# Tidying helper signatures and the signal table in the GLA section of a hand-synchronised GLA/GDN trunk kernel

A Trainium2 kernel in raw Bass, reviewed for correctness before it was run.

## The reference

~~~python
import math
import jax, jax.numpy as jnp
from jax import lax
import numpy as np
D_MODEL = 1024
BATCH = 1
SEQ = 512
DEPTH = 2
DEC_BATCH = 8
DEC_SEQ = 16
PAST_LEN = 1024
CHUNK = 64
N_MIXERS = 2
N_GLA_LAYERS = (DEPTH + 1) // 2
N_GDN_LAYERS = DEPTH // 2
DEEPNORM_ALPHA = (2.0 * DEPTH) ** 0.25
DEEPNORM_BETA = (8.0 * DEPTH) ** -0.25
LN_EPS = 1e-5
RMS_EPS = 1e-6
L2_EPS = 1e-6
FFN_RES = 0.5
GLA_HEADS = 4
GLA_DK = D_MODEL // 2 // GLA_HEADS
GLA_DV = D_MODEL // GLA_HEADS
GLA_GATE_RANK = 16
GLA_GATE_TAU = 16.0
GLA_QK_W = GLA_HEADS * GLA_DK
GLA_V_W = GLA_HEADS * GLA_DV
GLA_IN = 2 * GLA_QK_W + 2 * GLA_V_W
GDN_HEAD_DIM = 128
GDN_QK_HEADS = D_MODEL // GDN_HEAD_DIM
GDN_V_HEADS = 2 * GDN_QK_HEADS
GDN_KEY_W = GDN_QK_HEADS * GDN_HEAD_DIM
GDN_VAL_W = GDN_V_HEADS * GDN_HEAD_DIM
GDN_CONV = 4
GDN_CONV_DIM = 2 * GDN_KEY_W + GDN_VAL_W
GDN_IN = GDN_CONV_DIM + GDN_VAL_W + 2 * GDN_V_HEADS
D_FF = ((8 * D_MODEL // 3 + 127) // 128) * 128
kernel_name = 'hybrid_gla_gdn_macaron_stream_step'
def layer_norm(x, g, b):
    xf = x.astype(jnp.float32)
    mu = jnp.mean(xf, -1, keepdims=True)
    var = jnp.mean(jnp.square(xf - mu), -1, keepdims=True)
    return ((xf - mu) * lax.rsqrt(var + LN_EPS) * g + b).astype(x.dtype)
def rms_norm(x, g):
    xf = x.astype(jnp.float32)
    return xf * lax.rsqrt(jnp.mean(xf * xf, -1, keepdims=True) + RMS_EPS) * g
def l2_norm(x):
    xf = x.astype(jnp.float32)
    return xf * lax.rsqrt(jnp.sum(xf * xf, -1, keepdims=True) + L2_EPS)
def swiglu_ffn(x, w_gu, w_d):
    gate, up = jnp.split(x @ w_gu, 2, axis=-1)
    return (jax.nn.silu(gate) * up) @ w_d
def to_chunks(a, chunk):
    b, t = a.shape[:2]
    a = a.reshape((b, t // chunk, chunk) + a.shape[2:])
    return jnp.moveaxis(a, (1, 3), (0, 2))
def from_chunks(a):
    a = jnp.moveaxis(a, (0, 2), (1, 3))
    b, n, c, h, d = a.shape
    return a.reshape(b, n * c, h, d)
def gla_recurrence(q, k, v, log_a, s0, chunk):
    mask = jnp.tril(jnp.ones((chunk, chunk), bool))
    def step(s, inp):
        qc, kc, vc, gc = inp
        bcum = jnp.cumsum(gc, axis=2)
        b_last = bcum[:, :, -1:, :]
        q_dec = qc * jnp.exp(bcum)
        k_inv = kc * jnp.exp(-bcum)
        att = jnp.where(mask, jnp.einsum('bhid,bhjd->bhij', q_dec, k_inv), 0.0)
        o = jnp.einsum('bhij,bhjv->bhiv', att, vc) + jnp.einsum('bhid,bhdv->bhiv', q_dec, s)
        k_end = kc * jnp.exp(b_last - bcum)
        s = jnp.exp(b_last[:, :, 0, :])[..., None] * s + jnp.einsum('bhjd,bhjv->bhdv', k_end, vc)
        return s, o
    f32 = jnp.float32
    xs = (to_chunks(q.astype(f32), chunk), to_chunks(k.astype(f32), chunk),
          to_chunks(v.astype(f32), chunk), to_chunks(log_a.astype(f32), chunk))
    s, o = lax.scan(step, s0.astype(f32), xs)
    return from_chunks(o), s
def gated_delta_recurrence(q, k, v, g, beta, s0, chunk):
    dk = q.shape[-1]
    tril_incl = jnp.tril(jnp.ones((chunk, chunk), bool))
    strict = jnp.tril(jnp.ones((chunk, chunk), bool), -1)
    eye = jnp.eye(chunk, dtype=jnp.float32)
    def step(s, inp):
        qc, kc, vc, gc, bc = inp
        gcum = jnp.cumsum(gc, axis=-1)
        diff = gcum[..., :, None] - gcum[..., None, :]
        decay = jnp.where(tril_incl, jnp.exp(jnp.where(tril_incl, diff, 0.0)), 0.0)
        kb = kc * bc[..., None]
        m = jnp.where(strict, jnp.einsum('bhid,bhjd->bhij', kb, kc) * decay, 0.0)
        rhs = jnp.concatenate([kb * jnp.exp(gcum)[..., None], vc * bc[..., None]], axis=-1)
        sol = lax.linalg.triangular_solve(eye + m, rhs, left_side=True, lower=True, unit_diagonal=True)
        w, u = sol[..., :dk], sol[..., dk:]
        v_new = u - jnp.einsum('bhid,bhdv->bhiv', w, s)
        att = jnp.einsum('bhid,bhjd->bhij', qc, kc) * decay
        o = (jnp.einsum('bhid,bhdv->bhiv', qc * jnp.exp(gcum)[..., None], s)
             + jnp.einsum('bhij,bhjv->bhiv', att, v_new))
        g_last = gcum[..., -1]
        k_end = kc * jnp.exp(g_last[..., None] - gcum)[..., None]
        s = jnp.exp(g_last)[..., None, None] * s + jnp.einsum('bhjd,bhjv->bhdv', k_end, v_new)
        return s, o
    f32 = jnp.float32
    xs = (to_chunks(q.astype(f32), chunk), to_chunks(k.astype(f32), chunk), to_chunks(v.astype(f32), chunk),
          to_chunks(g.astype(f32), chunk), to_chunks(beta.astype(f32), chunk))
    s, o = lax.scan(step, s0.astype(f32), xs)
    return from_chunks(o), s
def gla_mixer(x, s0, w_in, w_a1, w_a2, b_a, norm_g, w_o, chunk):
    b, t, _ = x.shape
    q, k, v, r = jnp.split(x @ w_in, [GLA_QK_W, 2 * GLA_QK_W, 2 * GLA_QK_W + GLA_V_W], axis=-1)
    q = q.reshape(b, t, GLA_HEADS, GLA_DK) * (GLA_DK ** -0.5)
    k = k.reshape(b, t, GLA_HEADS, GLA_DK)
    v = v.reshape(b, t, GLA_HEADS, GLA_DV)
    gate_logits = ((x @ w_a1) @ w_a2 + b_a).astype(jnp.float32)
    log_a = (jax.nn.log_sigmoid(gate_logits) / GLA_GATE_TAU).reshape(b, t, GLA_HEADS, GLA_DK)
    o, s = gla_recurrence(q, k, v, log_a, s0, chunk)
    o = rms_norm(o, norm_g).reshape(b, t, GLA_V_W) * jax.nn.silu(r.astype(jnp.float32))
    return o.astype(x.dtype) @ w_o, s
def gdn_mixer(x, s0, conv_hist, w_in, conv_w, a_log, dt_bias, norm_g, w_o, chunk):
    b, t, _ = x.shape
    qkv, z, a, bt = jnp.split(x @ w_in, [GDN_CONV_DIM, GDN_CONV_DIM + GDN_VAL_W,
                                         GDN_CONV_DIM + GDN_VAL_W + GDN_V_HEADS], axis=-1)
    xp = jnp.concatenate([conv_hist.astype(qkv.dtype), qkv], axis=1)
    conv = xp[:, 0:t] * conv_w[0]
    for j in range(1, GDN_CONV):
        conv = conv + xp[:, j:j + t] * conv_w[j]
    new_hist = xp[:, t:]
    qkv = jax.nn.silu(conv)
    q, k, v = jnp.split(qkv, [GDN_KEY_W, 2 * GDN_KEY_W], axis=-1)
    rep = GDN_V_HEADS // GDN_QK_HEADS
    q = jnp.repeat(l2_norm(q.reshape(b, t, GDN_QK_HEADS, GDN_HEAD_DIM)) * (GDN_HEAD_DIM ** -0.5), rep, axis=2)
    k = jnp.repeat(l2_norm(k.reshape(b, t, GDN_QK_HEADS, GDN_HEAD_DIM)), rep, axis=2)
    v = v.reshape(b, t, GDN_V_HEADS, GDN_HEAD_DIM)
    beta = jax.nn.sigmoid(bt.astype(jnp.float32))
    g = -jnp.exp(a_log) * jax.nn.softplus(a.astype(jnp.float32) + dt_bias)
    o, s = gated_delta_recurrence(q, k, v, g, beta, s0, chunk)
    zg = jax.nn.silu(z.astype(jnp.float32)).reshape(b, t, GDN_V_HEADS, GDN_HEAD_DIM)
    o = (rms_norm(o, norm_g) * zg).reshape(b, t, GDN_VAL_W)
    return o.astype(x.dtype) @ w_o, s, new_hist
def trunk(x, s_gla, s_gdn, conv_hist, ln_g, ln_b, ffn1_w_gu, ffn1_w_d, ffn2_w_gu, ffn2_w_d,
          gla_w_in, gla_w_a1, gla_w_a2, gla_b_a, gla_norm_g, gla_w_o,
          gdn_w_in, gdn_conv_w, gdn_a_log, gdn_dt_bias, gdn_norm_g, gdn_w_o):
    chunk = min(CHUNK, x.shape[1])
    new_gla, new_gdn, new_conv = [], [], []
    for i in range(DEPTH):
        x = layer_norm(DEEPNORM_ALPHA * x + FFN_RES * swiglu_ffn(x, ffn1_w_gu[i], ffn1_w_d[i]), ln_g[i, 0], ln_b[i, 0])
        j = i // N_MIXERS
        if i % N_MIXERS == 0:
            y, s = gla_mixer(x, s_gla[:, j], gla_w_in[j], gla_w_a1[j], gla_w_a2[j], gla_b_a[j],
                             gla_norm_g[j], gla_w_o[j], chunk)
            new_gla.append(s)
        else:
            y, s, c = gdn_mixer(x, s_gdn[:, j], conv_hist[:, j], gdn_w_in[j], gdn_conv_w[j], gdn_a_log[j],
                                gdn_dt_bias[j], gdn_norm_g[j], gdn_w_o[j], chunk)
            new_gdn.append(s)
            new_conv.append(c)
        x = layer_norm(DEEPNORM_ALPHA * x + y, ln_g[i, 1], ln_b[i, 1])
        x = layer_norm(DEEPNORM_ALPHA * x + FFN_RES * swiglu_ffn(x, ffn2_w_gu[i], ffn2_w_d[i]), ln_g[i, 2], ln_b[i, 2])
    return x, jnp.stack(new_gla, 1), jnp.stack(new_gdn, 1), jnp.stack(new_conv, 1)
def setup_inputs(seed: int = 0) -> dict:
    key = jax.random.key(seed)
    ks = jax.random.split(key, 24)
    f32 = jnp.float32
    def nrm(k, shape, scale):
        return jax.random.normal(k, shape, f32) * scale
    dt = jnp.exp(jax.random.uniform(ks[22], (N_GDN_LAYERS, GDN_V_HEADS), f32, math.log(1e-3), math.log(1e-1)))
    return {
        'x_prompt': nrm(ks[0], (BATCH, SEQ, D_MODEL), 1.0),
        'x_sample': nrm(ks[1], (DEC_BATCH, DEC_SEQ, D_MODEL), 1.0),
        'state_gla': nrm(ks[2], (DEC_BATCH, N_GLA_LAYERS, GLA_HEADS, GLA_DK, GLA_DV), 0.5),
        'state_gdn': nrm(ks[3], (DEC_BATCH, N_GDN_LAYERS, GDN_V_HEADS, GDN_HEAD_DIM, GDN_HEAD_DIM), 0.5),
        'state_gdn_conv': nrm(ks[4], (DEC_BATCH, N_GDN_LAYERS, GDN_CONV - 1, GDN_CONV_DIM), 1.0),
        'ln_g': 1.0 + nrm(ks[5], (DEPTH, 3, D_MODEL), 0.02),
        'ln_b': nrm(ks[6], (DEPTH, 3, D_MODEL), 0.02),
        'ffn1_w_gu': nrm(ks[7], (DEPTH, D_MODEL, 2 * D_FF), D_MODEL ** -0.5),
        'ffn1_w_d': nrm(ks[8], (DEPTH, D_FF, D_MODEL), D_FF ** -0.5 * DEEPNORM_BETA),
        'ffn2_w_gu': nrm(ks[9], (DEPTH, D_MODEL, 2 * D_FF), D_MODEL ** -0.5),
        'ffn2_w_d': nrm(ks[10], (DEPTH, D_FF, D_MODEL), D_FF ** -0.5 * DEEPNORM_BETA),
        'gla_w_in': nrm(ks[11], (N_GLA_LAYERS, D_MODEL, GLA_IN), D_MODEL ** -0.5),
        'gla_w_a1': nrm(ks[12], (N_GLA_LAYERS, D_MODEL, GLA_GATE_RANK), D_MODEL ** -0.5),
        'gla_w_a2': nrm(ks[13], (N_GLA_LAYERS, GLA_GATE_RANK, GLA_QK_W), GLA_GATE_RANK ** -0.5),
        'gla_b_a': nrm(ks[14], (N_GLA_LAYERS, GLA_QK_W), 0.1),
        'gla_norm_g': 1.0 + nrm(ks[15], (N_GLA_LAYERS, GLA_DV), 0.02),
        'gla_w_o': nrm(ks[16], (N_GLA_LAYERS, GLA_V_W, D_MODEL), GLA_V_W ** -0.5 * DEEPNORM_BETA),
        'gdn_w_in': nrm(ks[17], (N_GDN_LAYERS, D_MODEL, GDN_IN), D_MODEL ** -0.5),
        'gdn_conv_w': nrm(ks[18], (N_GDN_LAYERS, GDN_CONV, GDN_CONV_DIM), GDN_CONV ** -0.5),
        'gdn_a_log': jnp.log(jax.random.uniform(ks[19], (N_GDN_LAYERS, GDN_V_HEADS), f32, 1.0, 16.0)),
        'gdn_dt_bias': dt + jnp.log(-jnp.expm1(-dt)),
        'gdn_norm_g': 1.0 + nrm(ks[20], (N_GDN_LAYERS, GDN_HEAD_DIM), 0.02),
        'gdn_w_o': nrm(ks[21], (N_GDN_LAYERS, GDN_VAL_W, D_MODEL), GDN_VAL_W ** -0.5 * DEEPNORM_BETA),
    }
def reference(x_prompt, x_sample, state_gla, state_gdn, state_gdn_conv, ln_g, ln_b,
              ffn1_w_gu, ffn1_w_d, ffn2_w_gu, ffn2_w_d,
              gla_w_in, gla_w_a1, gla_w_a2, gla_b_a, gla_norm_g, gla_w_o,
              gdn_w_in, gdn_conv_w, gdn_a_log, gdn_dt_bias, gdn_norm_g, gdn_w_o):
    f32 = jnp.float32
    nb = x_prompt.shape[0]
    zero_gla = jnp.zeros((nb, N_GLA_LAYERS, GLA_HEADS, GLA_DK, GLA_DV), f32)
    zero_gdn = jnp.zeros((nb, N_GDN_LAYERS, GDN_V_HEADS, GDN_HEAD_DIM, GDN_HEAD_DIM), f32)
    zero_conv = jnp.zeros((nb, N_GDN_LAYERS, GDN_CONV - 1, GDN_CONV_DIM), x_prompt.dtype)
    y_prompt, gla_p, gdn_p, conv_p = trunk(
        x_prompt, zero_gla, zero_gdn, zero_conv, ln_g, ln_b, ffn1_w_gu, ffn1_w_d, ffn2_w_gu, ffn2_w_d,
        gla_w_in, gla_w_a1, gla_w_a2, gla_b_a, gla_norm_g, gla_w_o,
        gdn_w_in, gdn_conv_w, gdn_a_log, gdn_dt_bias, gdn_norm_g, gdn_w_o)
    y_sample, gla_s, gdn_s, conv_s = trunk(
        x_sample, state_gla, state_gdn, state_gdn_conv, ln_g, ln_b, ffn1_w_gu, ffn1_w_d, ffn2_w_gu, ffn2_w_d,
        gla_w_in, gla_w_a1, gla_w_a2, gla_b_a, gla_norm_g, gla_w_o,
        gdn_w_in, gdn_conv_w, gdn_a_log, gdn_dt_bias, gdn_norm_g, gdn_w_o)
    return (y_prompt, y_sample, gla_p, gdn_p, conv_p, gla_s, gdn_s, conv_s)
_drawn_inputs = setup_inputs
def setup_inputs(seed=0):
    import zlib
    import numpy as np
    out = dict(_drawn_inputs(seed))
    spreads = {}
    factors = {'gla_norm_g': 8.0, 'gdn_norm_g': 8.0}
    for name, (base, spread) in spreads.items():
        noise = np.random.default_rng([zlib.crc32(name.encode()), seed]).standard_normal(out[name].shape)
        drawn = base * np.exp(spread * noise) if base else spread * noise
        out[name] = __import__('jax').numpy.asarray(drawn.astype(out[name].dtype))
    for name, factor in factors.items():
        out[name] = (out[name] * factor).astype(out[name].dtype)
    return out
~~~

## The kernel before

This version passed the check below.

Parts that the change does not touch are left out, as marked.

~~~python
from contextlib import ExitStack
import numpy as np
import concourse.bass as bass
from concourse import mybir
F32 = mybir.dt.float32
F32R = mybir.dt.float32r
U32 = mybir.dt.uint32
ALU = mybir.AluOpType
ACT = mybir.ActivationFunctionType
P = 128
D = 1024
KT = D // P
SEQ = 512
STREAMS, SLEN = 8, 16
TOK = SEQ + STREAMS * SLEN
TT = TOK // P
HALF = TOK // 2
PT = SEQ // P
DEPTH = 2
D_FF = 2816
FT = D_FF // P
GROUPS = (8, 7, 7)
N_FFN = 2 * DEPTH
GLA_HEADS = 4
GLA_CHUNK = 64
NCK = SEQ // GLA_CHUNK
GATE_TAU = 16.0
RANK = 16
GDN_KH = 8
GDN_VH = 16
CONV = 4
HIST = CONV - 1
XPW = HIST + SEQ + STREAMS * (HIST + SLEN)
XS0 = HIST + SEQ
LEVELS = 7
STREAM_LEVELS = 4
LN_EPS, RMS_EPS, L2_EPS = 1e-5, 1e-6, 1e-6
ALPHA = (2.0 * DEPTH) ** 0.25
NEG = -1.0e30
PLAN = [("ffn", 0), ("gla", 0), ("ffn", 1), ("ffn", 2), ("gdn", 0), ("ffn", 3)]
CH_FFN = 2 * FT + len(GROUPS) * KT
CH_GLA = GLA_HEADS * 6 + KT
CH_GDN = 2 * (GDN_KH // 2 * 6 + KT)
N_CHUNKS = sum({"ffn": CH_FFN, "gla": CH_GLA, "gdn": CH_GDN}[kind] for kind, _ in PLAN)
C_ID, C_ONES, C_L128, C_L64, C_L16, C_NEG128, C_NEG16, C_BO16 = (P * i for i in range(8))
C_MASK = 8 * P
C_M8 = C_MASK + LEVELS * P
C_MEAN = C_M8 + STREAMS
N_CONST = C_MEAN + 8
# ... lines 50 to 67 left out
def build(nc, wstream, x_in, consts, ln_cols, w_a1, w_a2, b_a, norm_cols, w_ab, a_dt, conv_w, hist_in,
          gla_s, gdn_s, y_out, gla_p_out, gdn_p_out, hist_out, gla_s_out, gdn_s_out):
    with ExitStack() as ctx:
        def sb(name, shape, dt=F32):
            return ctx.enter_context(nc.sbuf_tensor(name, shape, dt))
# ... lines 73 to 89 left out
        gem = ctx.enter_context(nc.psum_tensor("gem", [P, 2, 2, 512], F32))
        msc = ctx.enter_context(nc.psum_tensor("msc", [P, 4, 512], F32))
# ... lines 92 to 104 left out
        class Signal:
            def __init__(self, name, per=1, by=1, before=0):
                self.sem = ctx.enter_context(nc.semaphore(name))
# ... lines 108 to 111 left out
        class Tile:
            def __init__(self, b, per, i, j):
                self.n = i * per + (b + j)
                self.half = i * (per // 2) + (b + j) // 2
        def tile(b, per, i, j):
            return b + per * i + j if isinstance(i, int) else Tile(b, per, i, j)
        def number(T):
            return T.n if isinstance(T, Tile) else T
        def half(T):
            return T // 2 if isinstance(T, int) else T.half
        loaded = [Signal("chunk_loaded_even", by=16), Signal("chunk_loaded_odd", by=16)]
# ... lines 123 to 132 left out
        LN_OF = {("ffn", 0): 0, ("gla", 0): 1, ("ffn", 1): 2, ("ffn", 2): 3, ("gdn", 0): 4, ("ffn", 3): 5}
# ... lines 134 to 141 left out
        N_IN = 3
        def pe_tile(pe, T, par, kts, rh, rl, before=None):
            if not (isinstance(T, int) and T < 2):
                pe.wait_ge(evacuated[par].sem, evacuated[par].at(half(T) - 1))
            pe.wait_ge(lo_ready.sem, lo_ready.at(T))
            for k in range(kts):
                if before:
                    before(k)
                w_hi, w_lo = wh[:, par, k * P:(k + 1) * P], wl[:, par, k * P:(k + 1) * P]
                for n, (w, r) in enumerate(((w_hi, rh), (w_hi, rl), (w_lo, rh))):
                    for s in range(2):
                        mm = pe.matmul(gem[:, par, s, 0:HALF], w, r[:, k, s * HALF:(s + 1) * HALF],
                                       start=(k == 0 and n == 0), stop=(k == kts - 1 and n == 2))
            mm.then_inc(tile_done.sem, tile_done.by)
        def slot(par):
            return gem[:, par, :, 0:HALF]
        def halves(ap):
            return ap.rearrange("p (s n) -> p s n", s=2)
        def act_split(act, T, par):
            if isinstance(T, int) and T + 2 >= N_CHUNKS:
                return
            nxt = half(T) + 1
            act.wait_ge(loaded[par].sem, loaded[par].at(nxt))
            if not (isinstance(T, int) and T < 0):
                act.wait_ge(tile_done.sem, tile_done.at(T))
            act.copy(wh[:, par, :], raw[:, par, :]).then_inc(hi_ready.sem, hi_ready.by)
        def loop(eng, n, body, first=0, peel_first=False, peel_last=False):
            lo, hi = 0, n
            if peel_first:
                body(0)
                lo = 1
            if peel_last:
                hi = n - 1
            if hi - lo == 1:
                body(lo)
            elif hi > lo:
                with eng.Fori(lo, hi) as i:
                    body(i)
            if peel_last:
                body(n - 1)
        def sp_supply(sp):
            with sp.Fori(1, N_CHUNKS // 2) as i:
                for par in range(2):
                    T = tile(0, 2, i, par)
                    sp.wait_ge(lo_ready.sem, lo_ready.at(T) - 2)
                    sp.dma_start(raw[:, par, :], wstream[number(T)]).then_inc(loaded[par].sem, loaded[par].by)
        def pool_supply(pool, first, end):
            def body(i):
                for par in range(2):
                    T = tile(first, 2, i, par)
# ... lines 192 to 224 left out
        def act_ffn(act, occ):
            for g, n, f0, b_up, b_down in ffn_parts(occ):
                def up(i):
                    T = tile(b_up, 2, i, 0)
                    act.wait_ge(tile_done.sem, tile_done.at(T))
                    act_split(act, T, 0)
                    if not (isinstance(T, int) and T < 2):
                        act.wait_ge(evacuated[1].sem, evacuated[1].at(half(T) - 1))
                    act.activation(halves(gate), slot(0), ACT.Silu).then_inc(evacuated[0].sem, evacuated[0].by)
                    act_split(act, tile(b_up, 2, i, 1), 1)
                loop(act, n, up, peel_first=(occ == 0 and g == 0))
                last = g == len(GROUPS) - 1
                def down(i):
                    for par in range(2):
                        T = tile(b_down, 2, i, par)
# ... lines 240 to 243 left out
        def dve_ffn(dve, occ):
            for g, n, f0, b_up, b_down in ffn_parts(occ):
                def up(i):
                    T = tile(b_up, 2, i, 1)
                    dve.wait_ge(evacuated[0].sem, evacuated[0].at(half(T)))
                    dve.wait_ge(tile_done.sem, tile_done.at(T))
                    if not (isinstance(i, int) and f0 + i < 1):
                        dve.wait_ge(hid_lo.sem, hid_lo.at(f0 + i - 1))
                    dve.tensor_tensor(halves(hid), halves(gate), slot(1), ALU.mult)\
                       .then_inc(evacuated[1].sem, 1)
                    dve.wait_ge(evacuated[1].sem, evacuated[1].at(half(T)))
                    dve.tensor_copy(hh[:, i, :], hid).then_inc(hid_hi.sem, 1)
                    dve.wait_ge(hid_hi.sem, hid_hi.at(f0 + i))
# ... lines 257 to 263 left out
        def act_square(act, ph, T, par, i):
            k = i * 2 + (KT * LN_OF[ph] + par)
            act.wait_ge(evacuated[par].sem, evacuated[par].at(half(T)))
            if not (isinstance(k, int) and k < 1):
                act.wait_ge(sum_ready.sem, sum_ready.at(k - 1, 1))
            act.activation(zsq, x[:, i * 2 + par, :], ACT.Square).then_inc(sq_ready.sem, sq_ready.by)
        def dve_down(dve, ph, b_down, scale, stats):
            def body(i):
                for par in range(2):
                    T = tile(b_down, 2, i, par)
                    xt = x[:, i * 2 + par, :]
                    dve.wait_ge(tile_done.sem, tile_done.at(T))
                    dve.scalar_tensor_tensor(out=halves(xt), in0=halves(xt), scalar=scale, in1=slot(par),
                                             op0=ALU.mult, op1=ALU.add).then_inc(evacuated[par].sem, 1)
                    if not stats:
                        continue
                    k = i * 2 + (KT * LN_OF[ph] + par)
                    dve.wait_ge(evacuated[par].sem, evacuated[par].at(half(T)))
                    if isinstance(i, int) and i * 2 + par == 0:
                        dve.tensor_copy(zsum, xt).then_inc(sum_ready.sem, sum_ready.by)
# ... lines 284 to 305 left out
        def pe_ln(pe, ph):
            L = LN_OF[ph]
# ... lines 308 to 319 left out
        def act_ln(act, ph):
            L = LN_OF[ph]
# ... lines 322 to 331 left out
        def dve_ln(dve, ph):
            L = LN_OF[ph]
# ... lines 334 to 392 left out
        def transposes(pe, out, src, signal):
            for t in range(TT):
                mm = pe.transpose(out[:, col(t)], src[:, col(t)], ident)
            mm.then_inc(signal.sem, signal.by)
        def pe_tile_parts(pe, T, par, parts, need=None):
            if parts[0] == 0:
                if not (isinstance(T, int) and T < 2):
                    pe.wait_ge(evacuated[par].sem, evacuated[par].at(half(T) - 1))
                pe.wait_ge(lo_ready.sem, lo_ready.at(T))
            for k in parts:
# ... lines 403 to 411 left out
        def pe_first_pair(pe, kind, occ):
            need, b = xsplit_wait(pe, kind, occ), base[kind, occ]
            for k in range(KT // 2):
                pe_tile_parts(pe, b, 0, [k], need)
# ... lines 416 to 428 left out
        def act_projection(act, ph, b_down, stats):
            def down(i):
                for par in range(2):
                    T = tile(b_down, 2, i, par)
# ... lines 433 to 439 left out
        a_og = a_bs
        a_ket = view(12 * TOK, TT, P)
        a_att = view(13 * TOK, TT, P)
        a_vt = view(14 * TOK, TT, 2 * P)
        a_lah = view(16 * TOK, TT, P)
        a_o = view(16 * TOK, TT, 2 * P)
        a_sin = view(18 * TOK, STREAMS, 2, P)
        a_s = view(18 * TOK + 2048, 2 * P)
        a_vx = view(8 * TOK, STREAMS, P)
        a_f = view(8 * TOK, 2, P)
        a_sq = view(8 * TOK + 1024, 2 * P)
        a_la = view(18 * TOK + 2304, TT, 512)
        a_rank = view(10 * TOK, TOK)
        a_abs = view(8 * TOK, 2, 512)
        a_w1 = view(18 * TOK, KT, RANK)
        a_w2 = view(18 * TOK + 128, 512)
        a_b = view(18 * TOK + 640, 512)
        a_ss, a_std = small[:, 40:45], small[:, 48:53]
        gla = {n: Signal("gla_" + n, per=p) for n, p in dict(
            rank_mm=1, rank=1, logit_mm=TT, logit_act=3 * TT, la=TT, zeroed=1,
            lah=1, bc_mm=1, bs=1, v_mm=2, v=2, exp=2, kdiff=1, kexp=1, dec=3, ke_mm=1, ke=1, att_mm=1, att=1,
            s_zero=1, intra=TT, u_mm=NCK, o_mm=NCK, state=NCK, o=TT, qs_mm=1, qs=1, vx=2, su_mm=2, s_dec=2, s_new=2,
            sq=1, ss=1, std=1, rs=1, on=1, og_mm=2, og=2, split=2, mid=1).items()}
        a_param = Signal("gla_params_loaded", by=16)
        a_sld = Signal("gla_state_loaded", by=16)
        a_sst = Signal("gla_state_stored", per=2, by=16)
        def gla_tile(i, s, j, last):
            order = (4, 5, 0, 1, 2, 3).index(j)
            return tile(base["gla", 0] + 4, 6, i, order)
        GLA_ORDER = (4, 5, 0, 1, 2, 3)
        def pe_gla(pe, occ):
            b = base["gla", 0]
            L = LN_OF["ffn", 0]
            def first(j):
                pe_tile_parts(pe, b + j, j % 2, range(KT))
            pe_first_pair(pe, "gla", 0)
            pe.wait_ge(a_param.sem, 3 * 16)
            pe.wait_ge(x_ready.sem, x_ready.at(L, KT - 1))
            for s in range(2):
                for k in range(KT):
                    mm = pe.matmul(msc[0:RANK, s, 0:HALF], a_w1[:, k, :], x[:, k, s * HALF:(s + 1) * HALF],
                                   start=(k == 0), stop=(k == KT - 1))
            mm.then_inc(gla["rank_mm"].sem, gla["rank_mm"].by)
            pe.wait_ge(gla["rank"].sem, gla["rank"].at(0))
            for t in range(TT):
                if t >= 2:
                    pe.wait_ge(gla["la"].sem, gla["la"].at(0, t - 2))
                bank = msc[:, 2 + t % 2, :]
                pe.matmul(bank, a_rank[0:RANK, col(t)], a_w2[0:RANK, :], start=True, stop=False)
                pe.matmul(bank, ones[0:1, :], a_b[0:1, :], start=False, stop=True).then_inc(gla["logit_mm"].sem, gla["logit_mm"].by)
                if t:
                    pe_tile_parts(pe, b + 2, 0, range(2 * t - 2, 2 * t))
            first(3)
            def body(i, last=False):
                h = i
                def parts(a, b):
                    for n in range(a, b):
                        j = GLA_ORDER[n // KT]
                        if not (last and j < 4):
                            pe_tile_parts(pe, gla_tile(i, h, j, last), n // KT % 2, [n % KT])
                parts(0, 7)
                pe.wait_ge(gla["lah"].sem, gla["lah"].at(h))
                for t in range(TT):
                    mm = pe.matmul(flat[:, col(t)], a_lah[:, t, :], const(C_L64 if t < PT else C_L16),
                                   start=True, stop=True)
                mm.then_inc(gla["bc_mm"].sem, gla["bc_mm"].by)
                parts(7, 9)
                pe.wait_ge(evacuated[0].sem, evacuated[0].at(half(v_tile(i, 2))))
                transposes(pe, pair[1], a_in[2], gla["v_mm"])
                pe.wait_ge(gla["bs"].sem, gla["bs"].at(h))
                pe.wait_ge(evacuated[1].sem, evacuated[1].at(half(v_tile(i, 3))))
                transposes(pe, pair[0], a_in[3], gla["v_mm"])
                parts(9, 14)
                pe.wait_ge(gla["dec"].sem, gla["dec"].at(h, 2))
                pe.wait_ge(gla["v"].sem, gla["v"].at(h, 1))
                transposes(pe, pair[0], a_kd, gla["ke_mm"])
                for t in range(TT):
                    mm = pe.matmul(pair[1][:, col(t)], a_ki[:, col(t)], a_qd[:, col(t)], start=True, stop=True)
                mm.then_inc(gla["att_mm"].sem, gla["att_mm"].by)
                parts(14, 16)
                pe.wait_ge(gla["ke"].sem, gla["ke"].at(h))
                pe.wait_ge(gla["att"].sem, gla["att"].at(h))
                for n in range(NCK):
# ... lines 523 to 529 left out
                    if n >= 2:
                        pe.wait_ge(gla["state"].sem, gla["state"].at(h, n - 2))
                    pe.matmul(msc[:, 2 + c, 0:2 * P], a_ket[rows, t, :], a_vt[rows, t, :],
                                     start=True, stop=True)\
                       .then_inc(gla["u_mm"].sem, gla["u_mm"].by)
                    if n == 0:
                        pe.wait_ge(gla["s_zero"].sem, gla["s_zero"].at(h))
                    else:
                        pe.wait_ge(gla["state"].sem, gla["state"].at(h, n - 1))
                    pe.matmul(msc[rows, t % 2, 0:2 * P], a_qd[:, n * GLA_CHUNK:(n + 1) * GLA_CHUNK], a_s,
                                     start=False, stop=True, skip_group_check=True)\
                       .then_inc(gla["o_mm"].sem, gla["o_mm"].by)
                    if n < 7:
                        parts(16 + 3 * n, 19 + 3 * n)
                pe.wait_ge(a_sld.sem, a_sld.at(h))
                pe.wait_ge(gla["state"].sem, gla["state"].at(h, NCK - 1))
                for d in range(2):
                    for s in range(STREAMS):
                        c0 = SEQ + s * SLEN
                        mm = pe.matmul(msc[:, 2, d * P + s * SLEN:d * P + (s + 1) * SLEN], a_sin[:, s, d, :],
                                       a_qd[:, c0:c0 + SLEN], start=True, stop=True)
                mm.then_inc(gla["qs_mm"].sem, gla["qs_mm"].by)
                parts(37, 40)
                pe.wait_ge(gla["o"].sem, gla["o"].at(h, PT - 2))
                pe.wait_ge(gla["qs"].sem, gla["qs"].at(h))
                pe.matmul(msc[:, 0, 0:2 * P], a_att[:, PT, :], a_vt[:, PT, :], start=True, stop=True,
                          skip_group_check=True)
# ... lines 557 to 561 left out
                for d in range(2):
                    pe.wait_ge(gla["vx"].sem, gla["vx"].at(h, d))
                    if d == 1:
                        pe.wait_ge(gla["s_new"].sem, gla["s_new"].at(h, 0))
                    for g in range(2):
                        mm = pe.matmul(msc[:, 2 + g, :], a_ket[:, PT, :],
                                       a_vx[:, 4 * g:4 * g + 4, :].rearrange("p s n -> p (s n)"),
                                       start=True, stop=True)
                    mm.then_inc(gla["su_mm"].sem, gla["su_mm"].by)
                    if d == 0:
                        parts(42, 44)
                parts(44, 48)
                pe.wait_ge(gla["on"].sem, gla["on"].at(h))
                pe.wait_ge(gla["s_new"].sem, gla["s_new"].at(h, 1))
                for d in range(2):
                    for t in range(TT):
# ... lines 578 to 581 left out
        def v_tile(i, j):
            return tile(base["gla", 0], 6, i, j)
        def gla_loop(eng, body):
            with eng.Fori(0, GLA_HEADS - 1) as i:
                body(i)
            body(GLA_HEADS - 1, last=True)
        def act_gla(act, occ):
            b = base["gla", 0]
            def copy_in(T, par, j):
                act.wait_ge(tile_done.sem, tile_done.at(T))
                act.copy(halves(a_in[j]), slot(par)).then_inc(evacuated[par].sem, evacuated[par].by)
                act_split(act, T, par)
            copy_in(b, 0, 0)
            act.wait_ge(gla["rank_mm"].sem, gla["rank_mm"].at(0))
            act.copy(a_rank[0:RANK, :].rearrange("p (s n) -> p s n", s=2), msc[0:RANK, 0:2, 0:HALF])\
               .then_inc(gla["rank"].sem, gla["rank"].by)
            copy_in(b + 1, 1, 1)
            for t in range(TT):
                ab = a_abs[:, t % 2, :]
                act.wait_ge(gla["logit_mm"].sem, gla["logit_mm"].at(0, t))
                if t >= 2:
                    act.wait_ge(gla["la"].sem, gla["la"].at(0, t - 2))
                act.activation(ab, msc[:, 2 + t % 2, :], ACT.Abs).then_inc(gla["logit_act"].sem, gla["logit_act"].by)
                act.wait_ge(gla["logit_act"].sem, gla["logit_act"].at(0, 3 * t))
                act.activation(ab, ab, ACT.Exp, scale=-1.0).then_inc(gla["logit_act"].sem, gla["logit_act"].by)
                act.wait_ge(gla["logit_act"].sem, gla["logit_act"].at(0, 3 * t + 1))
                act.activation(ab, ab, ACT.Ln, bias=ones[:, 0:1]).then_inc(gla["logit_act"].sem, gla["logit_act"].by)
            copy_in(b + 2, 0, 2)
            copy_in(b + 3, 1, 3)
            def body(i, last=False):
                h = i
                def tile_out(n):
                    j, par = GLA_ORDER[n], n % 2
                    if last and j < 4:
                        return
                    T = gla_tile(i, h, j, last)
                    act.wait_ge(tile_done.sem, tile_done.at(T))
                    if j >= 4:
                        act.activation(halves(a_z[j - 4]), slot(par), ACT.Silu).then_inc(evacuated[par].sem, evacuated[par].by)
                    else:
                        act.copy(halves(a_in[j]), slot(par)).then_inc(evacuated[par].sem, evacuated[par].by)
                    act_split(act, T, par)
                act.dma_start(a_sin.rearrange("p s d n -> p s (d n)"), gla_s[h]).then_inc(a_sld.sem, a_sld.by)
                act.wait_ge(gla["v_mm"].sem, gla["v_mm"].at(h, 0))
                act.copy(a_vt[:, :, 0:P], tiles5(pair[1])).then_inc(gla["v"].sem, gla["v"].by)
                act.wait_ge(gla["v_mm"].sem, gla["v_mm"].at(h, 1))
                act.copy(a_vt[:, :, P:2 * P], tiles5(pair[0])).then_inc(gla["v"].sem, gla["v"].by)
                act.wait_ge(gla["bs"].sem, gla["bs"].at(h))
                act.activation(a_e, a_bs, ACT.Exp, scale=1.0 / GATE_TAU).then_inc(gla["exp"].sem, gla["exp"].by)
                act.activation(a_en, a_bs, ACT.Exp, scale=-1.0 / GATE_TAU).then_inc(gla["exp"].sem, gla["exp"].by)
                act.wait_ge(gla["kdiff"].sem, gla["kdiff"].at(h))
                act.activation(a_kd, a_kd, ACT.Exp, scale=1.0 / GATE_TAU).then_inc(gla["kexp"].sem, gla["kexp"].by)
                tile_out(0)
                act.wait_ge(gla["ke_mm"].sem, gla["ke_mm"].at(h))
                act.copy(a_ket, tiles5(pair[0])).then_inc(gla["ke"].sem, gla["ke"].by)
                tile_out(1)
                for n in range(NCK):
                    if n % 2:
                        act.wait_ge(gla["o_mm"].sem, gla["o_mm"].at(h, n))
                        act.copy(a_o[:, n // 2, :], msc[:, (n // 2) % 2, 0:2 * P]).then_inc(gla["o"].sem, gla["o"].by)
                    if n in (2, 5):
                        tile_out(2 if n == 2 else 3)
                act.wait_ge(gla["qs_mm"].sem, gla["qs_mm"].at(h))
                act.copy(a_f, msc[:, 2, 0:2 * P].rearrange("p (d n) -> p d n", d=2)).then_inc(gla["qs"].sem, gla["qs"].by)
                tile_out(4)
                act.wait_ge(gla["mid"].sem, gla["mid"].at(h))
# ... lines 648 to 656 left out
                tile_out(5)
                act.wait_ge(gla["s_new"].sem, gla["s_new"].at(h, 1))
                act.dma_start(gla_s_out[h], a_sin.rearrange("p s d n -> p s (d n)")).then_inc(a_sst.sem, a_sst.by)
                act.dma_start(gla_p_out[h], a_s).then_inc(a_sst.sem, a_sst.by)
# ... lines 661 to 663 left out
        def dve_gla(dve, occ):
# ... lines 665 to 671 left out
            def body(i, last=False):
# ... lines 673 to 687 left out
                dve.wait_ge(gla["exp"].sem, gla["exp"].at(h, 1))
                dve.wait_ge(evacuated[1].sem, evacuated[1].at(half(v_tile(i, 1))))
                dve.scalar_tensor_tensor(out=a_qd, in0=a_in[0], scalar=float(P) ** -0.5, in1=a_e,
                                                op0=ALU.mult, op1=ALU.mult)\
# ... lines 692 to 697 left out
                dve.wait_ge(gla["att_mm"].sem, gla["att_mm"].at(h))
                dve.memset(a_s, 0.0).then_inc(gla["s_zero"].sem, gla["s_zero"].by)
                dve.copy_predicated(a_att[:, 0:PT, :], over_tiles(const(C_L64), PT).bitcast(U32),
                                    tiles5(pair[1])[:, 0:PT, :])
                dve.copy_predicated(a_att[:, PT, :], const(C_L16).bitcast(U32), pair[1][:, SEQ:TOK])\
                   .then_inc(gla["att"].sem, gla["att"].by)
                for n in range(NCK):
                    dve.wait_ge(gla["u_mm"].sem, gla["u_mm"].at(h, n))
                    dve.wait_ge(gla["o_mm"].sem, gla["o_mm"].at(h, n))
                    end = (n + 1) * GLA_CHUNK - 1
                    if n == 0:
                        dve.wait_ge(gla["s_zero"].sem, gla["s_zero"].at(h))
                    else:
                        dve.wait_ge(gla["state"].sem, gla["state"].at(h, n - 1))
                    dve.scalar_tensor_tensor(out=a_s, in0=a_s, scalar=a_e[:, end:end + 1],
                                                    in1=msc[:, 2 + n % 2, 0:2 * P], op0=ALU.mult, op1=ALU.add)\
                       .then_inc(gla["state"].sem, gla["state"].by)
                dve.wait_ge(gla["qs_mm"].sem, gla["qs_mm"].at(h))
                dve.wait_ge(gla["mid"].sem, gla["mid"].at(h))
                ends = a_e[:, SEQ:TOK].rearrange("p (s n) -> p s n", n=SLEN)[:, :, SLEN - 1:SLEN]\
                    .broadcast_to([P, STREAMS, P])
                for d in range(2):
                    if d:
                        dve.wait_ge(gla["su_mm"].sem, gla["su_mm"].at(h, 0))
                    v = a_vt[:, PT, d * P:(d + 1) * P].unsqueeze(1).broadcast_to([P, STREAMS, P])
                    m = bc(cs[:, C_M8:C_M8 + STREAMS], P)
                    dve.tensor_tensor(a_vx, v, m, ALU.mult).then_inc(gla["vx"].sem, gla["vx"].by)
                    dve.tensor_tensor(a_sin[:, :, d, :], a_sin[:, :, d, :], ends, ALU.mult).then_inc(gla["s_dec"].sem, gla["s_dec"].by)
                    dve.wait_ge(gla["su_mm"].sem, gla["su_mm"].at(h, d))
                    dve.wait_ge(gla["s_dec"].sem, gla["s_dec"].at(h, d))
                    dve.tensor_tensor(a_sin[:, :, d, :], a_sin[:, :, d, :],
                                             msc[:, 2:4, :].rearrange("p b (s n) -> p (b s) n", n=P), ALU.add)\
                       .then_inc(gla["s_new"].sem, gla["s_new"].by)
                dve.wait_ge(gla["sq"].sem, (h + 1) * TT)
                dve.tensor_scalar(a_ss, a_ss, 1.0 / (2 * P), RMS_EPS, ALU.mult, ALU.add).then_inc(gla["ss"].sem, gla["ss"].by)
                dve.wait_ge(gla["std"].sem, gla["std"].at(h))
                dve.reciprocal(a_std, a_std).then_inc(gla["rs"].sem, gla["rs"].by)
                dve.wait_ge(gla["rs"].sem, gla["rs"].at(h))
                dve.tensor_tensor(a_o, a_o, bc(a_std, 2 * P), ALU.mult).then_inc(gla["on"].sem, gla["on"].by)
                for d in range(2):
                    dve.wait_ge(gla["og_mm"].sem, gla["og_mm"].at(h, d))
                    dve.wait_ge(evacuated[d].sem, evacuated[d].at(half(gla_tile(i, h, 4 + d, last))))
                    if d:
                        dve.wait_ge(gla["split"].sem, gla["split"].at(h, 0))
                    dve.scalar_tensor_tensor(out=a_og, in0=pair[d], scalar=nrm[:, d:d + 1], in1=a_z[d],
                                                    op0=ALU.mult, op1=ALU.mult)\
                       .then_inc(gla["og"].sem, gla["og"].by)
                    split_hidden(dve, a_og, h, d, h, gla)
            gla_loop(dve, body)
            dve_down(dve, ("gla", 0), b + GLA_HEADS * 6, ALPHA, stats=True)
        split_hi = Signal("mixed_hi_ready")
        def split_hidden(dve, src, slot_pair, d, step, S):
            to = slot_pair * 2 + d
            k = step * 2 + (d + (0 if S is gla else 2 * GLA_HEADS))
            dve.wait_ge(S["og"].sem, S["og"].at(step, d))
            dve.tensor_copy(hh[:, to, :], src).then_inc(split_hi.sem, 1)
            dve.wait_ge(split_hi.sem, k + 1)
            dve.tensor_tensor(hl[:, to, :], src, hh[:, to, :].bitcast(F32), ALU.subtract)\
               .then_inc(S["split"].sem, S["split"].by)
        NU = 2 * TT
        d_in = [view(j * TOK, TOK) for j in range(4)]
        d_xp, d_acc = view(4 * TOK, XPW), view(4 * TOK + XPW, XPW)
        AT = 4 * TOK + 2 * XPW
# ... lines 761 to 787 left out
        GN = ("g", "beta", "eg", "ke", "ngc", "neg_eg", "egl")
        NQ = len(GN)
# ... lines 790 to 805 left out
        TH = TT * GDN_VH
# ... lines 807 to 823 left out
        Z_PARTS = 4 * KT
        LEVEL_PARTS = {1: (18, 19), 2: (19, 24), 3: (24, 26), 4: (26, 26), 5: (26, 30), 6: (30, 32)}
        SEQ_PARTS = ((32, 33, 34, 35), (35, 35, 36, 37), (37, 37, 38, 39), (39, 39, 40, 40))
        CHAINS = ((slice(0, 4), 0, LEVELS), (slice(4, 8), 2, LEVELS), (slice(8, 10), 0, STREAM_LEVELS))
        def gdn_start(s_half):
            return base["gdn", 0] + 4 + s_half * (4 * 6 + KT)
        def gdn_tile(hf, i, n, last):
            return tile(gdn_start(hf), 6, i, n - 4 if last else n)
        def unit(v, t):
# ... lines 833 to 838 left out
        ML = {}
        for lv, c, us, bank, n in chain_items():
            ML[lv, c] = len(ML)
        PX = {k: i for i, k in enumerate(k for k in ML if k[0] > 0)}
        XX = {k: i for i, k in enumerate(k for k in ML if k[0] > 0 and k[0] < CHAINS[k[1]][2] - 1)}
# ... lines 844 to 846 left out
        def pe_gdn(pe, occ):
            b = base["gdn", 0]
            L = LN_OF[PLAN[PLAN.index(("gdn", 0)) - 1]]
            def first(j):
                pe_tile_parts(pe, b + j, j % 2, range(KT))
            pe_first_pair(pe, "gdn", 0)
# ... lines 853 to 874 left out
            pe.wait_ge(gdn["cact"].sem, gdn["cact"].at(0, 2))
            def body(hf, i, last=False):
                s = i + 4 * hf
                def parts(a, b):
# ... lines 879 to 881 left out
                parts(0, 1)
                pe.wait_ge(gdn["s_new"].sem, gdn["s_new"].at(s - 1, 1))
                pe.wait_ge(conv_act.sem, conv_act.at(s * 4))
                transposes(pe, pair[0], d_in[0], gdn["qk_mm"])
# ... lines 886 to 974 left out
                for t in range(PT):
                    if t == 0:
                        pe.wait_ge(gdn["s_zero"].sem, gdn["s_zero"].at(s))
                        pe.wait_ge(gdn["u"].sem, gdn["u"].at(s, ML[LEVELS - 1, 1]))
                    else:
                        pe.wait_ge(gdn["state"].sem, gdn["state"].at(s, t - 1))
                    both = d_s.rearrange("p v n -> p (v n)")
                    pe.matmul(ks, d_kq[:, 0, col(t)], both, start=True, stop=True)
# ... lines 983 to 1010 left out
                    for v in range(2):
                        mm = pe.matmul(o[:, col(v)], d_at[:, unit(v, t), :], d_vn[:, v, :], start=True, stop=True)
                    mm.then_inc(gdn["o_mm"].sem, gdn["o_mm"].by)
                    pe.wait_ge(gdn["ke"].sem, gdn["ke"].at(s, t))
                    for v in range(2):
                        mm = pe.matmul(ks[:, col(v)], d_ke[:, v, :], d_vn[:, v, :], start=True, stop=True)
                    mm.then_inc(gdn["su_mm"].sem, gdn["su_mm"].by)
                    parts(c, d)
                pe.wait_ge(gdn["a"].sem, gdn["a"].at(s, PT))
# ... lines 1020 to 1025 left out
                for v in range(2):
                    mm = pe.matmul(o[:, col(v)], d_at[:, unit(v, PT), :], d_vn[:, v, :], start=True, stop=True)
                mm.then_inc(gdn["o_mm"].sem, gdn["o_mm"].by)
                parts(41, 43)
                pe.wait_ge(gdn["ke"].sem, gdn["ke"].at(s, PT))
                pe.wait_ge(gdn["state"].sem, gdn["state"].at(s, PT - 1))
                def stream_update(v):
                    pe.wait_ge(gdn["vx"].sem, gdn["vx"].at(s, v))
                    for g in range(2):
                        mm = pe.matmul(msc[:, g, :], d_ke[:, v, :],
# ... lines 1036 to 1046 left out
                parts(45, 48)
                pe.wait_ge(gdn["s_new"].sem, gdn["s_new"].at(s, 0))
                stream_update(1)
                pe.wait_ge(gdn["og"].sem, gdn["og"].at(s, 0))
# ... lines 1051 to 1054 left out
        def proj_start(hf):
            return base["gdn", 0] + (4 + 4 * 6 if hf == 0 else CH_GDN - KT)
        def gdn_loop(eng, hf, body):
            n = GDN_KH // 2 - hf
            with eng.Fori(0, n) as i:
# ... lines 1060 to 1062 left out
        def act_gdn(act, occ):
            b = base["gdn", 0]
            def conv_in(T, par, tilenum, first):
                act.wait_ge(tile_done.sem, tile_done.at(T))
                if not first:
# ... lines 1068 to 1070 left out
                act.copy(d_xp[:, XS0:XPW].rearrange("p (s n) -> p s n", s=STREAMS)[:, :, HIST:],
                                gem[:, par, 1, SEQ - HALF:HALF].rearrange("p (s n) -> p s n", s=STREAMS))\
                   .then_inc(evacuated[par].sem, evacuated[par].by)
                act_split(act, T, par)
            def conv_out(j, tilenum, freed=None):
# ... lines 1076 to 1105 left out
            def body(hf, i, last=False):
# ... lines 1107 to 1111 left out
                def tile_out(j):
                    T = gdn_tile(hf, i, j, last)
# ... lines 1114 to 1118 left out
                    act.wait_ge(gdn["att"].sem, gdn["att"].at(s, 1))
                    act.activation(halves(d_z[j - 4]), slot(j % 2), ACT.Silu).then_inc(evacuated[j % 2].sem, evacuated[j % 2].by)
                    act_split(act, T, j % 2)
                for j in range(2):
# ... lines 1123 to 1201 left out
                tile_out(5)
                act.wait_ge(gdn["s_new"].sem, gdn["s_new"].at(s, 1))
                act.dma_start(gdn_s_out[s], d_sin).then_inc(d_sst.sem, d_sst.by)
                act.dma_start(gdn_p_out[s], d_s).then_inc(d_sst.sem, d_sst.by)
# ... lines 1206 to 1208 left out
        def dve_gdn(dve, occ):
            b = base["gdn", 0]
            def conv(T, par, tilenum, head, j, first=False, taps=range(CONV)):
                if 0 in taps and not first:
                    dve.wait_ge(conv_act.sem, conv_act.at(tilenum - 1))
                seg = d_xp[:, XS0:XPW].rearrange("p (s n) -> p s n", s=STREAMS)
                old = hist[:, head, j * 24:(j + 1) * 24].rearrange("p (s n) -> p s n", s=STREAMS)
                if 0 in taps:
                    dve.tensor_copy(seg[:, :, 0:HIST], old).then_inc(gdn["conv_h"].sem, gdn["conv_h"].by)
                    dve.wait_ge(gdn["conv_h"].sem, gdn["conv_h"].at(tilenum))
                    dve.wait_ge(evacuated[par].sem, evacuated[par].at(half(T)))
                for r in taps:
                    tap = convw[:, head, j * CONV + r:j * CONV + r + 1]
# ... lines 1222 to 1269 left out
            conv(b + 3, 1, 3, 0, 3)
            dve.memset(d_os, 0.0).then_inc(gdn["s_new"].sem, gdn["s_new"].by)
            dve.memset(d_ors, 0.0).then_inc(gdn["og"].sem, gdn["og"].by)
            dve.memset(d_rs, 0.0).then_inc(d_sst.sem, d_sst.by)
# ... lines 1274 to 1447 left out
        PE_OF = {"ffn": pe_ffn, "gla": pe_gla, "gdn": pe_gdn}
        ACT_OF = {"ffn": act_ffn, "gla": act_gla, "gdn": act_gdn}
        DVE_OF = {"ffn": dve_ffn, "gla": dve_gla, "gdn": dve_gdn}
# ... lines 1451 to 1551 left out
def kernel(**ins):
# ... lines 1553 to 1585 left out
    args = [nc.dram_tensor(k, v.shape, mybir.dt.from_np(v.dtype), kind="ExternalInput").ap()
            for k, v in arrays.items()]
    args += [nc.dram_tensor(k, s, F32, kind="ExternalOutput").ap() for k, s in outs.items()]
# ... lines 1589 to 1600 left out
~~~

## The change

The change removes code that no longer does anything. The `loop` helper loses its `first` argument, the GLA signal table loses the `intra` entry, and `gla_tile` drops its `s` and `last` arguments. `gla_tile` also takes a weight tile's position from the shared `GLA_ORDER` tuple instead of a second copy of the same order. The instructions, their order and every wait value are meant to stay as they were.

~~~diff
--- before.py
+++ after.py
@@ -164,9 +164,9 @@
             act.wait_ge(loaded[par].sem, loaded[par].at(nxt))
             if not (isinstance(T, int) and T < 0):
                 act.wait_ge(tile_done.sem, tile_done.at(T))
             act.copy(wh[:, par, :], raw[:, par, :]).then_inc(hi_ready.sem, hi_ready.by)
-        def loop(eng, n, body, first=0, peel_first=False, peel_last=False):
+        def loop(eng, n, body, peel_first=False, peel_last=False):
             lo, hi = 0, n
             if peel_first:
                 body(0)
                 lo = 1
@@ -457,17 +457,16 @@
         a_ss, a_std = small[:, 40:45], small[:, 48:53]
         gla = {n: Signal("gla_" + n, per=p) for n, p in dict(
             rank_mm=1, rank=1, logit_mm=TT, logit_act=3 * TT, la=TT, zeroed=1,
             lah=1, bc_mm=1, bs=1, v_mm=2, v=2, exp=2, kdiff=1, kexp=1, dec=3, ke_mm=1, ke=1, att_mm=1, att=1,
-            s_zero=1, intra=TT, u_mm=NCK, o_mm=NCK, state=NCK, o=TT, qs_mm=1, qs=1, vx=2, su_mm=2, s_dec=2, s_new=2,
+            s_zero=1, u_mm=NCK, o_mm=NCK, state=NCK, o=TT, qs_mm=1, qs=1, vx=2, su_mm=2, s_dec=2, s_new=2,
             sq=1, ss=1, std=1, rs=1, on=1, og_mm=2, og=2, split=2, mid=1).items()}
         a_param = Signal("gla_params_loaded", by=16)
         a_sld = Signal("gla_state_loaded", by=16)
         a_sst = Signal("gla_state_stored", per=2, by=16)
-        def gla_tile(i, s, j, last):
-            order = (4, 5, 0, 1, 2, 3).index(j)
-            return tile(base["gla", 0] + 4, 6, i, order)
         GLA_ORDER = (4, 5, 0, 1, 2, 3)
+        def gla_tile(i, j):
+            return tile(base["gla", 0] + 4, 6, i, GLA_ORDER.index(j))
         def pe_gla(pe, occ):
             b = base["gla", 0]
             L = LN_OF["ffn", 0]
             def first(j):
@@ -495,9 +494,9 @@
                 def parts(a, b):
                     for n in range(a, b):
                         j = GLA_ORDER[n // KT]
                         if not (last and j < 4):
-                            pe_tile_parts(pe, gla_tile(i, h, j, last), n // KT % 2, [n % KT])
+                            pe_tile_parts(pe, gla_tile(i, j), n // KT % 2, [n % KT])
                 parts(0, 7)
                 pe.wait_ge(gla["lah"].sem, gla["lah"].at(h))
                 for t in range(TT):
                     mm = pe.matmul(flat[:, col(t)], a_lah[:, t, :], const(C_L64 if t < PT else C_L16),
@@ -613,9 +612,9 @@
                 def tile_out(n):
                     j, par = GLA_ORDER[n], n % 2
                     if last and j < 4:
                         return
-                    T = gla_tile(i, h, j, last)
+                    T = gla_tile(i, j)
                     act.wait_ge(tile_done.sem, tile_done.at(T))
                     if j >= 4:
                         act.activation(halves(a_z[j - 4]), slot(par), ACT.Silu).then_inc(evacuated[par].sem, evacuated[par].by)
                     else:
@@ -735,9 +734,9 @@
                 dve.wait_ge(gla["rs"].sem, gla["rs"].at(h))
                 dve.tensor_tensor(a_o, a_o, bc(a_std, 2 * P), ALU.mult).then_inc(gla["on"].sem, gla["on"].by)
                 for d in range(2):
                     dve.wait_ge(gla["og_mm"].sem, gla["og_mm"].at(h, d))
-                    dve.wait_ge(evacuated[d].sem, evacuated[d].at(half(gla_tile(i, h, 4 + d, last))))
+                    dve.wait_ge(evacuated[d].sem, evacuated[d].at(half(gla_tile(i, 4 + d))))
                     if d:
                         dve.wait_ge(gla["split"].sem, gla["split"].at(h, 0))
                     dve.scalar_tensor_tensor(out=a_og, in0=pair[d], scalar=nrm[:, d:d + 1], in1=a_z[d],
                                                     op0=ALU.mult, op1=ALU.mult)\
~~~

## The check

The check is the build for the chip, then a run in the instruction-level simulator with its race detector on. The run must end, and the outputs must be finite and agree with the reference within bounds. The ways it can end:

A. it passes
B. a data race: two accesses to the same memory (SBUF, PSUM or DRAM) that nothing orders, a PSUM bank conflict among them
C. a semaphore race: a wait that different increments can meet, or an increment or clear that is not ordered with a wait and can change what the wait sees
D. deadlock or hang: instructions wait on each other for ever, whether the build finds the cycle, the simulator stops, or the run times out
E. NaN or inf turns up in an output or on the way
F. wrong values: finite, but they differ from the reference by more than the check allows
G. a read of memory that was never written or still holds another tile's data, or an access out of bounds
H. the build refuses the kernel: no space, an operand or instruction that the hardware rules do not allow, or a check of the builder such as low-precision accumulation
I. the chip stops the program with an error

## The review, before the run

The earlier version passes, so the question is whether any edit alters an emitted instruction, a wait value or a name that is still used.

**`gla_tile` values.** The old body computed `(4, 5, 0, 1, 2, 3).index(j)` and never read `s` or `last`. The new body uses `GLA_ORDER.index(j)`, and `GLA_ORDER = (4, 5, 0, 1, 2, 3)` is the same tuple. It is bound in the same scope before any call. `j` is always a Python int, taken from `GLA_ORDER[n // KT]`, from `GLA_ORDER[n]`, or as `4 + d`.

With numbers:
- `CH_FFN` is 2·22 + 3·8 = 68, so `base["gla", 0]` is 68 and the helper starts at 72.
- For i = 0, j = 4 and 5 give tiles 72 and 73, and j = 0..3 give 74..77. These are the next head's q, k and v tiles, which `v_tile(i + 1, j)` also names as 68 + 6 + j.
- For the peeled head i = 3, j = 4 and 5 give 90 and 91. The projection starts at `b + GLA_HEADS * 6` = 92, so no tile is skipped or repeated.
- Under `Fori`, `tile` still builds `Tile(72, 6, i, order)`, so `half` is 3i + (72 + order) // 2 as before.

**Call sites of `gla_tile`.** Three are visible and all are converted:
- PE: `pe_tile_parts(pe, gla_tile(i, j), n // KT % 2, [n % KT])`.
- ScalarE: `T = gla_tile(i, j)`.
- VectorE: `half(gla_tile(i, 4 + d))`.

The arguments land in the right places: `i` is the loop index or 3, and `j` is the weight column. On the VectorE side, d = 0 and 1 at i = 0 both give half 36, each on its own parity signal. The skip `if not (last and j < 4)` remains at the callers, so the last head still emits only its two gate tiles.

**Removal of `intra`.** No visible wait or increment names it. The `a_att[:, PT, :]` matmul ends its statement without a `then_inc`. In the chunk loop, VectorE waits on `u_mm` and `o_mm`, and ScalarE waits on `o_mm` before copying `msc[:, (n // 2) % 2, 0:2 * P]`. The intra matmul and the accumulating `a_qd` matmul are on the same PE stream, and the Trainium skill's "PSUM" page says matmuls complete in program order. A wait on `o_mm` therefore covers the intra product. The seven omitted lines at the head of that loop have to hold the row slice, the bank wait and the intra matmul. An increment on `gla["intra"]` there would raise `KeyError`, but nothing shown would consume it.

**Semaphores.** One fewer is allocated, which only relaxes the semaphore limit. All other `per` values are unchanged, so no `at(...)` shifts.

**`loop`.** Its body never read `first`. The visible call is `loop(act, n, up, peel_first=(occ == 0 and g == 0))`, by keyword. Only an omitted caller passing `first=` or a fourth positional argument could break, either with a `TypeError` or by moving a flag into `peel_first`. Neither is likely for an argument that had no effect. `def first(j)` and the `first` parameters of `conv`, `conv_in` and `pool_supply` are separate names.

**Buffers, PSUM banks, numerics.** No access pattern, engine, dtype, start/stop flag or wait order changes. Reuse of `a_in`, `a_z`, `gem`, `msc` and `a_sin` is ordered by the same lines as before, and there are no new uninitialised reads.

**Least trusted place.** The omitted callers: lines 192–224 and 284–305, among other left-out ranges, for `loop`, 523–529 for `intra`, and the rest of the GLA bodies for an unconverted `gla_tile` call. A miss there would stop the build in Python; it would not race or give wrong numbers.

Chances: A 95%, B 0.5%, C 0.5%, D 0.5%, E 0.2%, F 0.6%, G 0.2%, H 2.4%, I 0.1%.

Forecast: A

## The result

The version passed the check.

## Which parts matter

Each of these was run through the same check:

- the change without its part at lines 168 to 168 (from `def loop(eng, n, body, first=0, peel_first=False, peel_last=False):`) of the kernel before: passed the check
- the change without its part at lines 461 to 461 (from `s_zero=1, intra=TT, u_mm=NCK, o_mm=NCK, state=NCK, o=TT, qs_mm=1, qs=1`) of the kernel before: passed the check

## Why

The check passed, and the edits explain it: each removes a name or argument that reached no emitted instruction, or recomputes the same tile number.

**Tile numbers in the GLA head loop.** This edit could have done most harm, since `gla_tile` feeds wait values on three engines. The old body looked up `(4, 5, 0, 1, 2, 3).index(j)` and used neither `s` nor `last`. The new body looks up `GLA_ORDER.index(j)` in an equal tuple.

On PE and ScalarE, `j` comes from `GLA_ORDER[n // KT]` or `GLA_ORDER[n]`. In the new code the index undoes the lookup, so the six tiles of a trip are numbered 0 to 5 in whatever order the tuple lists its six distinct entries. In the old code they were numbered so because the two tuples were equal. In the VectorE call, `gla_tile(i, 4 + d)`, nothing cancels: 4 and 5 must stand in the first two places.

`PLAN` and `CH_FFN` = 2·22 + 3·8 = 68 place the GLA tiles from 68 on, so the helper starts at 72. At i = 0, VectorE waits for half 36 on each parity. At i = 3 the two gate tiles are 90 and 91, and `dve_down` starts at `b + GLA_HEADS * 6` = 92.

A small slip would have been to return `tile(base["gla", 0] + 4, 6, i, j)`.
- The first call at i = 0 has j = 4, so it would name tile 76 in place of 72.
- PE would then wait, at the start of `parts(0, 7)`, on `evacuated[0]` at half 37 instead of 35. The copies before the loop have evacuated only tiles 68 and 70 on that parity, halves 34 and 35.
- ScalarE's next evacuations come in `tile_out`. These stand after its wait on `gla["v_mm"]`, and PE emits that increment after `parts(7, 9)`.
- PE would wait for ScalarE, and ScalarE for PE: a deadlock (not run).

**Call sites.** A call left with four arguments would have raised a `TypeError` while the kernel was built. The pass rules that out for every call the build executes, omitted lines included.

**The `intra` entry.** The version without it passes, so no executed line looks up `gla["intra"]`; one would have raised `KeyError`. The run that keeps the entry also passes, so an idle semaphore neither helps nor hurts. For the chunk loop, the order of ScalarE's copies after the matmuls rests on `o_mm`. ScalarE waits with `act.wait_ge(gla["o_mm"].sem, gla["o_mm"].at(h, n))` before copying `msc[:, (n // 2) % 2, 0:2 * P]`, and the counted matmul is the accumulating one. The slip here would have been to drop an entry that still had an increment or a wait.

**The `first` argument of `loop`.** The body starts from `lo, hi = 0, n` and never reads it. The run with the old signature and the run without it both pass. So no executed caller passes `first=`, and none passes a fourth positional value whose shift into `peel_first` upsets the check.

**Not settled.** The `gla_tile` hunks were not left out in any run, so their neutrality rests on the arithmetic above and on the full pass. Identity of the two instruction streams was not compared directly; removing a `Signal` may also give later semaphores other numbers. The passes show only that nothing the check sees depends on either.

## On a chip

By the code shown, the instructions and wait values match the earlier version's, so this version leaves open on a chip whatever that version left open. The one difference is a semaphore fewer and perhaps other semaphore numbers; nothing shown says whether the chip would notice.

## The review in hindsight

The forecast was right. The deciding step was evaluating the helper instead of trusting the rename: the old body "never read `s` or `last`", the tuple is the same, and real tile numbers (72, 90, 91, then 92 for the projection) join up without a gap.

It also placed the remaining risk well. It argued that a miss in the omitted callers "would stop the build in Python; it would not race or give wrong numbers", apart from a flag shifting into `peel_first`, which it named separately. The full pass closes the `KeyError` and `TypeError` cases, and the two left-out runs show that the check passes with or without the `first` and `intra` parts.

One cross-check was available. In the new code the index cancels against the tuple lookup on PE and ScalarE, so the tile numbers there can be read off as 0 to 5. Comparing the two tuples, as the review did, is still what shows that the old code gave the same numbers.

## What to carry to other kernels

When a clean-up drops an argument, check that the old body never read it and that every call is converted; positional arguments deserve a second look, because a removed parameter shifts the ones after it. When a semaphore entry is dropped, search for both its increments and its waits, and name the other signal that orders the buffer. When a table replaces a copy of itself, compute the resulting indices for the first and the peeled last trip and see that they meet the tiles on either side.
